# A change to a kernel

A Trainium2 kernel in Tile. Each change is traced through the code before it is run; then its result is given, and at the end why.

## The reference

~~~python
import numpy as np
def setup_inputs():
    batch, m, k, n = 16, 512, 512, 512
    return {
        "a": np.random.randn(batch, k, m).astype(np.float32),
        "b": np.random.randn(batch, n, k).astype(np.float32),
    }
def reference(a: np.ndarray, b: np.ndarray) -> np.ndarray:
    return np.matmul(a.transpose(0, 2, 1), b.transpose(0, 2, 1)).astype(np.float32)
import numpy as _np_drawn
_drawn = setup_inputs
def setup_inputs():
    _np_drawn.random.seed(27415084)
    return _drawn()
~~~

## The kernel

This version passes the check below.

~~~python
from contextlib import ExitStack
import concourse.bass as bass
import concourse.tile as tile
from concourse import bass_utils, mybir
from concourse.masks import make_identity
from concourse._compat import with_exitstack
@with_exitstack
def kernel_body(
    ctx: ExitStack,
    tc: tile.TileContext,
    a: bass.AP,
    b: bass.AP,
    out: bass.AP,
):
    nc = tc.nc
    P = 128
    B, K, M = a.shape
    _, N, _ = b.shape
    KO = K // P
    KJ = KO // 2
    MO = M // P
    NO = N // P
    assert B % 2 == 0
    f32 = mybir.dt.float32
    cdt = mybir.dt.bfloat16
    a_v = a.rearrange("b (ki ko) m -> b ki ko m", ko=KO)
    b_v = b.rearrange("b (ni no) k -> b ni no k", no=NO)
    out_v = out.rearrange("b (mi mo) n -> b mi mo n", mo=MO)
    LOADS = 4
    OUTS = 7
    LAG = 5
    with tc.tile_critical():
        sb = lambda name, shape, dt: ctx.enter_context(nc.sbuf_tensor(name, shape, dt))
        ps = lambda name, shape, dt: ctx.enter_context(nc.psum_tensor(name, shape, dt))
        sem = tc.alloc_semaphore
        a_sb = [sb(f"a_sb{s}", [P, KO, M], f32) for s in range(LOADS)]
        b_sb = [sb(f"b_sb{s}", [P, NO, K], f32) for s in range(LOADS)]
        o_sb = [sb(f"o_sb{s}", [P, MO, N], f32) for s in range(OUTS)]
        a_bf = [sb(f"a_bf{s}", [P, KO, M], cdt) for s in range(2)]
        b_bf = [sb(f"b_bf{s}", [P, NO, K], cdt) for s in range(2)]
        bt_sb = [sb(f"bt_sb{s}", [P, KJ, N], f32) for s in range(2)]
        identity = sb("identity", [P, P], f32)
        bt_ps = [ps(f"bt_ps{s}", [P, KJ, NO, P], f32) for s in range(2)]
        o_ps = [ps(f"o_ps{s}", [P, N], f32) for s in range(MO)]
        a_in = [sem(f"a_in{s}") for s in range(LOADS)]
        b_in = [sem(f"b_in{s}") for s in range(LOADS)]
        o_out = [sem(f"o_out{s}") for s in range(OUTS)]
        turned = sem("turned")
        summed = sem("summed")
        id_go = sem("id_go")
        bc_go = sem("bc_go")
        bt_go = sem("bt_go")
        ac_go = sem("ac_go")
        ac2_go = sem("ac2_go")
        oa_go = sem("oa_go")
        od_go = sem("od_go")
        def transposes(pe, x, y):
            w = b_bf[x][:].bitcast(f32).rearrange("p no (pk j) -> p no j pk", j=KJ)
            for j in range(KJ):
                for no in range(NO):
                    last = pe.transpose(bt_ps[y][:, j, no, :], w[:, no, j, :], identity[:])
            last.then_inc(turned, 1)
        def take(pe, s):
            pe.wait_ge(s, 1).then_inc(s, -1)
        def matmuls(pe, x, y, waits):
            a_r = a_bf[x][:].rearrange("p rk (pm rm) -> p rk rm pm", rm=MO)
            bt_h = bt_sb[y][:].bitcast(cdt).rearrange("p j (n h) -> p j h n", h=2)
            for rm in range(MO):
                waits(rm)
                for rk in range(KO):
                    last = pe.matmul(
                        o_ps[rm][:],
                        a_r[:, rk, rm, :],
                        bt_h[:, rk // 2, rk % 2, :],
                        start=(rk == 0),
                        stop=(rk == KO - 1),
                    )
                last.then_inc(summed, 1)
        def run_sp(sp):
            for i in range(B + LAG):
                s, use = i % LOADS, i // LOADS
                if i < B:
                    if use:
                        sp.wait_ge(turned, i - LOADS + 1)
                    sp.dma_start(b_sb[s][:], b_v[i]).then_inc(b_in[s], 16)
                    if use:
                        sp.wait_ge(summed, MO * (i - LOADS) + 1)
                    sp.dma_start(a_sb[s][:], a_v[i]).then_inc(a_in[s], 16)
                j = i - LAG
                if j >= 0:
                    if j + 2 < B:
                        sp.wait_ge(summed, MO * (j + 2))
                    else:
                        sp.wait_ge(summed, MO * (B - 1))
                        for s in (oa_go, od_go):
                            sp.wait_ge(s, 2 * (j + 3 - B))
                    sp.dma_start(out_v[j], o_sb[j % OUTS][:]).then_inc(o_out[j % OUTS], 16)
            for s in range(OUTS):
                sp.wait_ge(o_out[s], 16 * len(range(s, B, OUTS)))
        def run_pool(pool):
            pool.memset(identity[:], 0.0).then_inc(id_go, 1)
            pool.wait_ge(id_go, 1)
            pool.affine_select(
                out=identity[:],
                in_=identity[:],
                compare_op=mybir.AluOpType.not_equal,
                fill=1.0,
                base=0,
                pattern=[[-1, P]],
                channel_multiplier=1,
            ).then_inc(id_go, 1)
        def run_dve(dve):
            def cast(i):
                dve.wait_ge(b_in[i % LOADS], 16 * (i // LOADS + 1))
                dve.tensor_copy(b_bf[i % 2][:], b_sb[i % LOADS][:]).then_inc(bc_go, 1)
            def turn(i):
                dve.wait_ge(turned, i + 1)
                dve.tensor_copy(
                    bt_sb[i % 2][:].rearrange("p j (ni no) -> p j ni no", no=NO),
                    bt_ps[i % 2][:].rearrange("p j no ni -> p j ni no"),
                ).then_inc(bt_go, 1)
            dve.sem_inc(od_go, 2)
            cast(0)
            cast(1)
            turn(0)
            for i in range(B):
                if i + 2 < B:
                    turn(i + 1)
                if i >= OUTS:
                    dve.wait_ge(o_out[i % OUTS], 16 * (i // OUTS))
                for rm in (0, 2):
                    dve.wait_ge(summed, MO * i + rm + 1)
                    dve.tensor_copy(o_sb[i % OUTS][:, rm, :], o_ps[rm][:]).then_inc(od_go, 1)
                    if rm == 0 and i + 2 < B:
                        cast(i + 2)
                if i + 2 == B:
                    turn(i + 1)
                    s = (i + 1) % LOADS
                    dve.wait_ge(a_in[s], 16 * ((i + 1) // LOADS + 1))
                    dve.tensor_copy(
                        a_bf[(i + 1) % 2][:, KO // 2:, :], a_sb[s][:, KO // 2:, :]
                    ).then_inc(ac2_go, 1)
        def run_act(act):
            def cast(i, part=slice(None)):
                act.wait_ge(a_in[i % LOADS], 16 * (i // LOADS + 1))
                act.copy(a_bf[i % 2][:, part, :], a_sb[i % LOADS][:, part, :]).then_inc(ac_go, 1)
            act.sem_inc(oa_go, 2)
            cast(0)
            for i in range(B):
                if i + 2 < B:
                    cast(i + 1)
                if i >= OUTS:
                    act.wait_ge(o_out[i % OUTS], 16 * (i // OUTS))
                for rm in (1, 3):
                    act.wait_ge(summed, MO * i + rm + 1)
                    act.copy(o_sb[i % OUTS][:, rm, :], o_ps[rm][:]).then_inc(oa_go, 1)
                if i + 2 == B:
                    cast(i + 1, slice(0, KO // 2))
        def run_pe(pe):
            def steady(rm):
                take(pe, (od_go, oa_go)[rm % 2])
            def last(rm):
                pe.wait_ge((od_go, oa_go)[rm % 2], 1 + rm // 2)
            def multiply(x, y, waits):
                take(pe, bt_go)
                take(pe, ac_go)
                matmuls(pe, x, y, waits)
            def turn(x):
                take(pe, bc_go)
                transposes(pe, x, x)
            pe.wait_ge(id_go, 2)
            turn(0)
            with pe.Fori(0, B // 2 - 1) as _i:
                turn(1)
                multiply(0, 0, steady)
                turn(0)
                multiply(1, 1, steady)
            multiply(0, 0, steady)
            turn(1)
            pe.wait_ge(ac2_go, 1)
            multiply(1, 1, last)
        run_sp(nc.sync)
        run_pool(nc.gpsimd)
        run_dve(nc.vector)
        run_act(nc.scalar)
        run_pe(nc.tensor)
_INS = ['a', 'b']
_OUTS = [((16, 512, 512), 'float32')]
def kernel(**inputs):
    import numpy as _np
    import concourse.bacc as _bacc
    import concourse.tile as _tile
    from concourse import mybir as _mybir
    from concourse.bass_utils import run_bass_kernel_spmd as _run
    nc = _bacc.Bacc("TRN2", target_bir_lowering=False, num_devices=1)
    arrays, args = {}, []
    for name in _INS:
        a = _np.ascontiguousarray(inputs[name])
        if a.dtype.kind in "iu":
            a = a.astype(_np.int64)
        arrays[f"in_{name}_dram"] = a
        args.append(nc.dram_tensor(f"in_{name}_dram", a.shape, _mybir.dt.from_np(a.dtype), kind="ExternalInput").ap())
    for i, (shape, dtype) in enumerate(_OUTS):
        dt = _mybir.dt.from_np(_np.dtype(dtype))
        args.append(nc.dram_tensor(f"out_{i}_dram", shape, dt, kind="ExternalOutput").ap())
    with _tile.TileContext(nc) as tc:
        kernel_body(tc, *args)
    r = _run(nc, [arrays], core_ids=[0])
    got = tuple(r.results[0][f"out_{i}_dram"] for i in range(len(_OUTS)))
    return got[0]
~~~

## The check

Each version is built for the chip and then run in the instruction-level simulator with its race detector on. The run must end, and the outputs must be finite and agree with the reference within bounds. A version can fail by a data race, a semaphore race, a deadlock, NaN or inf, wrong values, a read of memory that it has not written, or a refusal by the build. The simulator fills memory that was never written with NaN and refuses most reads of bytes that still belong to an earlier tile. Tile gives a tile its slot at its first write; tiles of one tag take their slots in the order in which the code first writes them, while other ready work may be reordered; a deadlock over slots is found when the kernel is built.

## Change 1, to the kernel above

~~~diff
--- before.py
+++ after.py
@@ -41,7 +41,7 @@
         bt_sb = [sb(f"bt_sb{s}", [P, KJ, N], f32) for s in range(2)]
         identity = sb("identity", [P, P], f32)
         bt_ps = [ps(f"bt_ps{s}", [P, KJ, NO, P], f32) for s in range(2)]
-        o_ps = [ps(f"o_ps{s}", [P, N], f32) for s in range(MO)]
+        o_ps = [ps(f"o_ps{s}", [P, MO // 2, N], f32) for s in range(2)]
         a_in = [sem(f"a_in{s}") for s in range(LOADS)]
         b_in = [sem(f"b_in{s}") for s in range(LOADS)]
         o_out = [sem(f"o_out{s}") for s in range(OUTS)]
@@ -52,49 +52,30 @@
         bt_go = sem("bt_go")
         ac_go = sem("ac_go")
         ac2_go = sem("ac2_go")
+        od_go = sem("od_go")
         oa_go = sem("oa_go")
-        od_go = sem("od_go")
-        def transposes(pe, x, y):
-            w = b_bf[x][:].bitcast(f32).rearrange("p no (pk j) -> p no j pk", j=KJ)
-            for j in range(KJ):
-                for no in range(NO):
-                    last = pe.transpose(bt_ps[y][:, j, no, :], w[:, no, j, :], identity[:])
-            last.then_inc(turned, 1)
-        def take(pe, s):
-            pe.wait_ge(s, 1).then_inc(s, -1)
-        def matmuls(pe, x, y, waits):
-            a_r = a_bf[x][:].rearrange("p rk (pm rm) -> p rk rm pm", rm=MO)
-            bt_h = bt_sb[y][:].bitcast(cdt).rearrange("p j (n h) -> p j h n", h=2)
-            for rm in range(MO):
-                waits(rm)
-                for rk in range(KO):
-                    last = pe.matmul(
-                        o_ps[rm][:],
-                        a_r[:, rk, rm, :],
-                        bt_h[:, rk // 2, rk % 2, :],
-                        start=(rk == 0),
-                        stop=(rk == KO - 1),
-                    )
-                last.then_inc(summed, 1)
         def run_sp(sp):
+            def load(i):
+                s, use = i % LOADS, i // LOADS
+                if use:
+                    sp.wait_ge(turned, i - LOADS + 1)
+                sp.dma_start(b_sb[s][:], b_v[i]).then_inc(b_in[s], 16)
+                if use:
+                    sp.wait_ge(summed, MO * (i - LOADS) + 1)
+                sp.dma_start(a_sb[s][:], a_v[i]).then_inc(a_in[s], 16)
+            def store(j):
+                if j + 2 < B:
+                    sp.wait_ge(summed, MO * (j + 1) + 3)
+                else:
+                    sp.wait_ge(summed, MO * (B - 1))
+                    sp.wait_ge(od_go, 1 if j + 2 == B else 4)
+                    sp.wait_ge(oa_go, 1 if j + 2 == B else 3)
+                sp.dma_start(out_v[j], o_sb[j % OUTS][:]).then_inc(o_out[j % OUTS], 16)
             for i in range(B + LAG):
-                s, use = i % LOADS, i // LOADS
                 if i < B:
-                    if use:
-                        sp.wait_ge(turned, i - LOADS + 1)
-                    sp.dma_start(b_sb[s][:], b_v[i]).then_inc(b_in[s], 16)
-                    if use:
-                        sp.wait_ge(summed, MO * (i - LOADS) + 1)
-                    sp.dma_start(a_sb[s][:], a_v[i]).then_inc(a_in[s], 16)
-                j = i - LAG
-                if j >= 0:
-                    if j + 2 < B:
-                        sp.wait_ge(summed, MO * (j + 2))
-                    else:
-                        sp.wait_ge(summed, MO * (B - 1))
-                        for s in (oa_go, od_go):
-                            sp.wait_ge(s, 2 * (j + 3 - B))
-                    sp.dma_start(out_v[j], o_sb[j % OUTS][:]).then_inc(o_out[j % OUTS], 16)
+                    load(i)
+                if i >= LAG:
+                    store(i - LAG)
             for s in range(OUTS):
                 sp.wait_ge(o_out[s], 16 * len(range(s, B, OUTS)))
         def run_pool(pool):
@@ -109,6 +90,22 @@
                 pattern=[[-1, P]],
                 channel_multiplier=1,
             ).then_inc(id_go, 1)
+        def cast_a(eng, i, part):
+            s = i % LOADS
+            eng.wait_ge(a_in[s], 16 * (i // LOADS + 1))
+            copy = eng.copy if eng is nc.scalar else eng.tensor_copy
+            return copy(a_bf[i % 2][:, part, :], a_sb[s][:, part, :])
+        def copy_out(eng, i, rm, n=slice(None)):
+            s = i % OUTS
+            q = rm if isinstance(rm, int) else rm.stop - 1
+            if s != i:
+                eng.wait_ge(o_out[s], 16 * (i // OUTS))
+            eng.wait_ge(summed, MO * i + q + 1)
+            copy = eng.copy if eng is nc.scalar else eng.tensor_copy
+            h = q // 2
+            p = rm - 2 * h if isinstance(rm, int) else slice(None)
+            go = oa_go if eng is nc.scalar else od_go
+            copy(o_sb[s][:, rm, n], o_ps[h][:, p, n]).then_inc(go, 1)
         def run_dve(dve):
             def cast(i):
                 dve.wait_ge(b_in[i % LOADS], 16 * (i // LOADS + 1))
@@ -119,66 +116,76 @@
                     bt_sb[i % 2][:].rearrange("p j (ni no) -> p j ni no", no=NO),
                     bt_ps[i % 2][:].rearrange("p j no ni -> p j ni no"),
                 ).then_inc(bt_go, 1)
-            dve.sem_inc(od_go, 2)
+            dve.sem_inc(od_go, 1)
             cast(0)
             cast(1)
             turn(0)
-            for i in range(B):
-                if i + 2 < B:
-                    turn(i + 1)
-                if i >= OUTS:
-                    dve.wait_ge(o_out[i % OUTS], 16 * (i // OUTS))
-                for rm in (0, 2):
-                    dve.wait_ge(summed, MO * i + rm + 1)
-                    dve.tensor_copy(o_sb[i % OUTS][:, rm, :], o_ps[rm][:]).then_inc(od_go, 1)
-                    if rm == 0 and i + 2 < B:
-                        cast(i + 2)
-                if i + 2 == B:
-                    turn(i + 1)
-                    s = (i + 1) % LOADS
-                    dve.wait_ge(a_in[s], 16 * ((i + 1) // LOADS + 1))
-                    dve.tensor_copy(
-                        a_bf[(i + 1) % 2][:, KO // 2:, :], a_sb[s][:, KO // 2:, :]
-                    ).then_inc(ac2_go, 1)
+            for i in range(B - 2):
+                turn(i + 1)
+                copy_out(dve, i, slice(0, 2))
+                cast(i + 2)
+            copy_out(dve, B - 2, slice(0, 2))
+            turn(B - 1)
+            cast_a(dve, B - 1, slice(KO // 2, KO)).then_inc(ac2_go, 1)
+            copy_out(dve, B - 1, 0)
+            copy_out(dve, B - 1, 2)
+            copy_out(dve, B - 1, 3, slice(N // 2, N))
         def run_act(act):
-            def cast(i, part=slice(None)):
-                act.wait_ge(a_in[i % LOADS], 16 * (i // LOADS + 1))
-                act.copy(a_bf[i % 2][:, part, :], a_sb[i % LOADS][:, part, :]).then_inc(ac_go, 1)
-            act.sem_inc(oa_go, 2)
-            cast(0)
-            for i in range(B):
-                if i + 2 < B:
-                    cast(i + 1)
-                if i >= OUTS:
-                    act.wait_ge(o_out[i % OUTS], 16 * (i // OUTS))
-                for rm in (1, 3):
-                    act.wait_ge(summed, MO * i + rm + 1)
-                    act.copy(o_sb[i % OUTS][:, rm, :], o_ps[rm][:]).then_inc(oa_go, 1)
-                if i + 2 == B:
-                    cast(i + 1, slice(0, KO // 2))
+            act.sem_inc(oa_go, 1)
+            cast_a(act, 0, slice(None)).then_inc(ac_go, 1)
+            for i in range(B - 2):
+                cast_a(act, i + 1, slice(None)).then_inc(ac_go, 1)
+                copy_out(act, i, slice(2, 4))
+            cast_a(act, B - 1, slice(0, KO // 2)).then_inc(ac_go, 1)
+            copy_out(act, B - 2, slice(2, 4))
+            copy_out(act, B - 1, 1)
+            copy_out(act, B - 1, 3, slice(0, N // 2))
         def run_pe(pe):
-            def steady(rm):
-                take(pe, (od_go, oa_go)[rm % 2])
-            def last(rm):
-                pe.wait_ge((od_go, oa_go)[rm % 2], 1 + rm // 2)
-            def multiply(x, y, waits):
-                take(pe, bt_go)
-                take(pe, ac_go)
-                matmuls(pe, x, y, waits)
+            def take(s):
+                pe.wait_ge(s, 1).then_inc(s, -1)
             def turn(x):
-                take(pe, bc_go)
-                transposes(pe, x, x)
+                take(bc_go)
+                w = b_bf[x][:].bitcast(f32).rearrange("p no (pk j) -> p no j pk", j=KJ)
+                for j in range(KJ):
+                    for no in range(NO):
+                        last = pe.transpose(bt_ps[x][:, j, no, :], w[:, no, j, :], identity[:])
+                last.then_inc(turned, 1)
+            def half(x, h, wait):
+                a_r = a_bf[x][:].rearrange("p rk (pm rm) -> p rk rm pm", rm=MO)
+                bt_h = bt_sb[x][:].bitcast(cdt).rearrange("p j (n h) -> p j h n", h=2)
+                wait((od_go, oa_go)[h])
+                for q in range(2):
+                    for rk in range(KO):
+                        last = pe.matmul(
+                            o_ps[h][:, q, :],
+                            a_r[:, rk, 2 * h + q, :],
+                            bt_h[:, rk // 2, rk % 2, :],
+                            start=(rk == 0),
+                            stop=(rk == KO - 1),
+                        )
+                    last.then_inc(summed, 1)
+            def multiply(x):
+                take(bt_go)
+                take(ac_go)
+                half(x, 0, take)
+                half(x, 1, take)
             pe.wait_ge(id_go, 2)
             turn(0)
             with pe.Fori(0, B // 2 - 1) as _i:
                 turn(1)
-                multiply(0, 0, steady)
+                multiply(0)
                 turn(0)
-                multiply(1, 1, steady)
-            multiply(0, 0, steady)
+                multiply(1)
+            take(bt_go)
+            take(ac_go)
+            half(0, 0, take)
             turn(1)
+            half(0, 1, take)
             pe.wait_ge(ac2_go, 1)
-            multiply(1, 1, last)
+            take(bt_go)
+            take(ac_go)
+            half(1, 0, lambda s: pe.wait_ge(s, 1))
+            half(1, 1, lambda s: pe.wait_ge(s, 1))
         run_sp(nc.sync)
         run_pool(nc.gpsimd)
         run_dve(nc.vector)
~~~

### Trace

1. Hunks in order.
 - `o_ps` goes from four `[P, N]` tensors to two `[P, MO // 2, N]` tensors.
 - `od_go` is allocated earlier. The old `transposes`, `take` and `matmuls` move into `run_pe`.
 - SP gets `load` and `store`, with a new threshold `MO * (j + 1) + 3` and new end thresholds on `od_go`/`oa_go`.
 - `cast_a` and `copy_out` are new helpers.
 - DVE now copies rm 0,1 of each batch and ACT copies rm 2,3. Each go semaphore is seeded with 1. In the last batch DVE takes 0, 2 and half of 3; ACT takes 1 and the other half of 3.
 - PE works in halves, and the last `turn(1)` sits between the halves of batch 14.

2. PSUM space. `bt_ps` is 2*4*128*4 = 4096 bytes, two banks, twice. `o_ps` is 2*512*4 = 4096 bytes, two banks, twice. The total is 8 banks, as before. Each `o_ps[h][:, q, :]` is 2048 bytes, one bank, so `start` at rk=0 clears only that bank. SBUF tensors are unchanged.

3. Operands. `copy_out(dve, i, slice(0, 2))` gives q=1, h=0 and reads `[P, 2, 512]` into `o_sb[s][:, 0:2, :]`. ACT's `slice(2, 4)` gives q=3, h=1 and has the same shape. For rm=3, p=1. For rm=2, h=1 and p=0. For rm=1, h=0 and p=1. All are in bounds, and fp32 is legal on both engines.

4. Can PE overwrite `o_ps` too early? `od_go` starts at 1. Batch 0 takes the seed, and batch i takes the increment of copy i-1. `oa_go` works the same way for h=1. Batches 0..14 take 15 tokens (seed plus copies 0..13), leaving 0 until copy 14 makes it 1. Batch 15 uses `pe.wait_ge(s, 1)`, which copy 14 meets first, because each engine issues its batch 15 copies after copy 14. Batch 15 is ordered behind the right copy in each half.

5. Store thresholds. For j=0 SP waits `summed` >= 7, the third group of batch 1. PE issued that group after taking both the `od_go` and `oa_go` tokens of copy 0, so `o_sb[0]` is complete. For j=13 it waits 59, with the same reasoning. For j=14 it waits `summed` >= 60, by which time all takes are done, then od >= 1 and oa >= 1: copy 14 on both engines. For j=15, od is 1+3=4 and oa is 1+2=3, matching the code.

6. Is `bt_sb` overwritten while matmuls of i-1 still read it? DVE's last `summed` wait before `turn(i + 1)` is only 4(i-1)+2. But `turn(i+1)` waits `turned` >= i+2, whose transposes PE issues after all of multiply i-1. The Trainium skill's tensor engine page states that MATMULs start and complete in program order. At the end, turn 15 is behind batch 14's first half, hence behind batch 13. That suspicion falls away.

7. `bt_ps`: transposes of i+1 follow multiply i-1, which took the `bt_go` of turn i-1. For `b_bf`, `cast(i + 2)` follows turn i, which waited `turned` >= i+1. `bc_go` tokens: 2+14 = 16; takes are 1+14+1 = 16. `bt_go` has 16 increments; takes are 14+2. `ac_go` has 1+14+1 = 16 and takes 14+2.

8. `a_bf`: ACT's cast of i+1 follows `copy_out(act, i-1, 2:4)`, which waited `summed` 4(i-1)+4, so batch i-1 is done. For 15, ACT waited through batch 13 and DVE waited `summed` 58. The two write disjoint halves, rk 0:2 and 2:4, and PE waits `ac2_go` and takes `ac_go`. The `a_sb` reload waits `summed` 4(i-4)+1, behind the `ac_go` take. The `b_sb` reload waits `turned` i-3, behind cast i-4.

9. Deadlock. On trip i DVE does turn i+1 (PE has b cast i+1 from the previous trip), then waits for half 0 of batch i, then casts i+2. PE's half 1 needs only ACT. At i=14 DVE waits `summed` 58, which half(0,0) supplies before PE's `turn(1)`. DVE then waits `turned` 16; `bc_go` 16 came from cast(15). ACT's cast of 15 needs load 15, which waits `turned` 12 and `summed` 45. SP's store 10 waits 47, after load 15. The `o_sb` ring: copy 7 needs store 0, issued at SP trip 5 after `summed` 7. No cycle appears.

10. Banks in the steady state. DVE reads both banks of `o_ps[0]` while PE writes `o_ps[1]`. ACT reads `o_ps[1]` while PE writes `o_ps[0]` of the next batch. Within batch 15, DVE reads (0,0) at `summed` 61 while PE writes (0,1); ACT reads (0,1) at 62; DVE reads (1,0) at 63 while PE writes (1,1). These are all different banks.

11. The last pair is different: `copy_out(act, B - 1, 3, slice(0, N // 2))` and `copy_out(dve, B - 1, 3, slice(N // 2, N))`. Both read `o_ps[1][:, 1, ...]`, columns 0:256 and 256:512 of one 2 KiB bank, on all 128 partitions. Both wait `summed` >= 64 and nothing else on each other. Is anything ordering them? DVE's previous copy waits 63 and is about 632 cycles at 0.96 GHz, near 660 ns; the fourth group is four 512-column matmuls, about 860 ns warm. Both engines are probably idle when 64 arrives and start together. No semaphore separates them.

12. Is read against read harmless? The bytes are disjoint and neither is a write. The Trainium skill's PSUM page says that any two different engines in one bank and quadrant at once raise PSUM_COLLISION, with ScalarE read against VectorE read included and disjoint columns no help, and readers mostly get wrong data. The kernel before the change never did this: DVE read `o_ps` 0 and 2, ACT 1 and 3. The code is inside `tile_critical` with hand-written semaphores, and no printed line orders the pair. The Trainium skill does not say whether the simulator's detector counts two reads.

13. Weighing. Tokens, store thresholds, buffer reuse and space all close. One fault remains, at the very end: ACT and DVE reading the same `o_ps[1]` bank unordered after `summed` 64. If the detector applies the bank rule to reads, the run should stop there as a bank conflict. If it considers only pairs with a write, the version should pass. The forecast is a bank conflict, with real doubt over read-read reporting.

Verdict before the run: it fails with a data race (chance of passing: 41 in 100).

### Result

The version failed with a data race.

~~~text
PsumBankConflict: PSUM bank conflict (core 0): Activation READ(o_ps1) and the earlier DVE READ(o_ps1) both use PSUM bank 7, partitions 0-31, and nothing orders them: the earlier instruction is DVE instruction #51 and engine Activation is only synchronized with DVE instructions through #48.
Prior Instruction I-274 : DVE TensorCopy wait:S[summed]>=64 out=[dt.float32@o_sb1_set+1792:[[2048, 128], [1, 256]]] in=[dt.float32@o_ps1_set+768:[[1024, 128], [1, 256]]]  update:S[od_go]++1
Current Instruction I-351 : ACT TensorCopy wait:S[summed]>=64 out=[dt.float32@o_sb1_set+1536:[[2048, 128], [1, 256]]] in=[dt.float32@o_ps1_set+512:[[1024, 128], [1, 256]]]  update:S[oa_go]++1
~~~

## Trying a fix

Step 11 found it: I-274 (DVE) and I-351 (ACT) are the two `rm` 3 copies, both waiting only for `summed` 64; bank 7 is `o_ps1`'s second. The repair must separate them by quadrant or order; splitting by partition keeps both engines sharing the copy.

~~~diff
--- before.py
+++ after.py
@@ -96,5 +96,5 @@
             copy = eng.copy if eng is nc.scalar else eng.tensor_copy
             return copy(a_bf[i % 2][:, part, :], a_sb[s][:, part, :])
-        def copy_out(eng, i, rm, n=slice(None)):
+        def copy_out(eng, i, rm, part=slice(None)):
             s = i % OUTS
             q = rm if isinstance(rm, int) else rm.stop - 1
@@ -106,5 +106,5 @@
             p = rm - 2 * h if isinstance(rm, int) else slice(None)
             go = oa_go if eng is nc.scalar else od_go
-            copy(o_sb[s][:, rm, n], o_ps[h][:, p, n]).then_inc(go, 1)
+            copy(o_sb[s][part, rm, :], o_ps[h][part, p, :]).then_inc(go, 1)
         def run_dve(dve):
             def cast(i):
@@ -130,5 +130,5 @@
             copy_out(dve, B - 1, 0)
             copy_out(dve, B - 1, 2)
-            copy_out(dve, B - 1, 3, slice(N // 2, N))
+            copy_out(dve, B - 1, 3, slice(P // 2, P))
         def run_act(act):
             act.sem_inc(oa_go, 1)
@@ -140,5 +140,5 @@
             copy_out(act, B - 2, slice(2, 4))
             copy_out(act, B - 1, 1)
-            copy_out(act, B - 1, 3, slice(0, N // 2))
+            copy_out(act, B - 1, 3, slice(0, P // 2))
         def run_pe(pe):
             def take(s):
~~~

ACT now reads partitions 0-63 and DVE 64-127 of bank 7, so they share no quadrant, and together they still write all of `o_sb[1][:, 3, :]`. Each engine issues as many copies as before, so the store's thresholds 4 and 3 stand. The main risk is a detector that compares whole banks, but the message names partitions 0-31, which points to quadrants. No second fault shows in the tail's token counts. Chance of passing: 88 in 100.

The patched version passed the check.

The pass confirms that the checker accepts the two reads of bank 7 in different quadrants; the patched version was not run on a chip. The patch cures the fault and keeps both engines on `rm` 3, but each copy now covers 512 columns instead of 256. The message shows `summed` 64 alone as the wait of the two copies; `copy_out` also issues a wait for `o_out[1]` before each, which does not order the pair. "Must separate them by quadrant or order" is too strong: one engine could copy it all.

## Why change 1 failed

The PSUM page that step 12 cites decides the case: two engines in one bank and quadrant collide, reads and disjoint columns included, while different quadrants ran clean. On a trn2 chip, overlapping reads of that kind give status 1004 and mostly wrong reader data; this version was not run on a chip. Before the change, each `o_ps[rm]` filled one bank and had one reader: DVE for 0 and 2, ACT for 1 and 3.

The trace in hindsight. The forecast was right. Step 11 decided it by finding both `summed` >= 64 copies on one 2 KiB bank with no semaphore between them, and step 12 supplied the bank rule for two reads; both hold. Recounted: 8 PSUM banks; 16 increments and 16 takes for each of `bc_go`, `bt_go` and `ac_go`; end values `od_go` 4 and `oa_go` 3, which the patched version keeps; `summed` thresholds 7, 45, 47, 58 and 59. The 660 ns and 860 ns in step 11 are estimates, and "probably idle" is a guess about timing that the message does not need. The first result settles the doubt left in steps 12 and 13: the detector does report read against read.

To carry over. When two of TensorE, ScalarE and VectorE access PSUM, check whether both accesses touch the same 2 KiB bank and the same quadrant, and whether a wait orders one after the other; two reads count as well, and disjoint bytes do not make them safe.
